# A change to a kernel

A Trainium2 kernel in raw Bass for eight cores. Each change is traced through the code before it is run; then its result is given, and at the end why.

## The inputs

From the reference program:

~~~python
D_MODEL = 1024
BATCH = 1
SEQ = 512
DEPTH = 1
HEAD_DIM = 128
GDN_HEADS = 4
GDN_QK = GDN_HEADS * HEAD_DIM
GDN_V = GDN_HEADS * HEAD_DIM
GDN_CONV = 4
GDN_CHUNK = 64
NSA_HEADS = 4
NSA_KV_GROUPS = 1
NSA_HPG = NSA_HEADS // NSA_KV_GROUPS
NSA_Q = NSA_HEADS * HEAD_DIM
NSA_KV = NSA_KV_GROUPS * HEAD_DIM
CMP_LEN = 32
CMP_STRIDE = 16
SLC_BLOCK = 64
SLC_TOPK = 16
WINDOW = 512
NSA_Q_BLOCK = 64
FORCE_SCORE = 1.0e4
MEM_LEN = 256
XA_HEADS = 4
XA_HEAD_DIM = D_MODEL // XA_HEADS
D_FF = ((8 * D_MODEL // 3 + 255) // 256) * 256
ROPE_THETA = 10000.0
LN_EPS = 1e-5
RMS_EPS = 1e-6
NEG = -1.0e30
ATTN_SCALE = HEAD_DIM ** -0.5
DN_ALPHA = (2 * DEPTH) ** 0.25
DN_BETA = (8 * DEPTH) ** -0.25
IN_SPLITS = (3 * GDN_QK, GDN_V, GDN_HEADS, GDN_HEADS, NSA_Q, 6 * NSA_KV, 3 * NSA_HEADS, D_MODEL, D_MODEL)
N_IN = sum(IN_SPLITS)
kernel_name = "hybrid_gdn_nsa_deepnorm_block"
~~~

The reference program's inputs, by name, type and shape, before any split over the cores:

~~~text
x: float32 [1, 512, 1024]
mem: float32 [1, 256, 1024]
positions: int32 [1, 512]
w_in: float32 [1, 1024, 5396]
gdn_conv_w: float32 [1, 4, 1536]
gdn_a_log: float32 [1, 4]
gdn_dt_bias: float32 [1, 4]
gdn_norm_w: float32 [1, 128]
cmp_pos_k: float32 [1, 32, 128]
cmp_pos_v: float32 [1, 32, 128]
cmp_k_w1: float32 [1, 4096, 128]
cmp_k_w2: float32 [1, 128, 128]
cmp_v_w1: float32 [1, 4096, 128]
cmp_v_w2: float32 [1, 128, 128]
w_up_gdn: float32 [1, 512, 1024]
w_up_nsa: float32 [1, 512, 1024]
w_mix_out: float32 [1, 1024, 1024]
ln1_g: float32 [1, 1024]
ln1_b: float32 [1, 1024]
xa_wq: float32 [1, 1024, 1024]
xa_wk: float32 [1, 1024, 1024]
xa_wv: float32 [1, 1024, 1024]
xa_wo: float32 [1, 1024, 1024]
ln2_g: float32 [1, 1024]
ln2_b: float32 [1, 1024]
ffn_w_gate: float32 [1, 1024, 2816]
ffn_w_up: float32 [1, 1024, 2816]
ffn_w_down: float32 [1, 2816, 1024]
ln3_g: float32 [1, 1024]
ln3_b: float32 [1, 1024]
~~~

## The kernel

This version passes the check below. Parts that the changes do not touch are left out, as marked.

~~~python
from contextlib import ExitStack
import numpy as np
import concourse.bass as bass
from concourse import mybir
F32 = mybir.dt.float32
F32R = mybir.dt.float32r
I32 = mybir.dt.int32
ALU = mybir.AluOpType
ACT = mybir.ActivationFunctionType
AX_X = mybir.AxisListType.X
NCORES = 8
P = 128
S, D, ML = 512, 1024, 256
T = S // NCORES
OWN = S - T
KD = D // P
R = S // P
H = 4
HD = 128
XH = 4
XD = D // XH
# ... lines 22 to 34 left out
COL_QG, COL_K, COL_V, COL_Z = 0, H * HD, 2 * H * HD, 3 * H * HD
COL_A = 4 * H * HD
COL_QN = COL_A + 2 * H
COL_KV6 = COL_QN + H * HD
COL_GN = COL_KV6 + 6 * HD
COL_GA = COL_GN + 3 * H
COL_GB = COL_GA + D
C_IDENT, C_UPPER, C_ONES, C_PAIR, C_LEVEL = 0, P, 2 * P, 3 * P, 4 * P
C_MASK = C_LEVEL + 2 * P
C_CMPADD, C_CMPVALID = C_MASK + S, C_MASK + S + 32
C_SEL = C_CMPVALID + 32
C_ALPHA = C_SEL + 64
C_INVF, C_SGN, C_EPSQ, C_EPSRMS, C_EPSLN = (C_ALPHA + P + n for n in range(5))
C_GROUPS = C_ALPHA + P + 5
C_VEC, C_DTB, C_ALOG = C_GROUPS + 20, C_GROUPS + 20 + 113, C_GROUPS + 20 + 117
C_HALF = C_ALOG + 4
C_NORMS = C_HALF + 4
C_ROWS = C_NORMS + 2 * P
# ... lines 53 to 59 stand in the diff
ROUND = 12582912.0
PI_SAFE = 3.1415925
# ... lines 62 to 69 stand in the diff
N_RING_STREAM = PLACE["ff", 0]
NRING = 6
FRESH = {("cmp", 1): 6, ("upb", 0): 7, ("mix", 0): 8, ("xq", 1): 9, ("xq", 2): 10, ("xq", 3): 11, ("xk", 0): 12, ("xk", 1): 13,
         ("xk", 2): 14, ("xk", 3): 15, ("xv", 0): 16, ("xv", 1): 17, ("xv", 2): 18, ("xv", 3): 19, ("ff", 11): 20}
HELD = {("ff", 12): ("upa", 0)}
NSLOT = NRING + len(FRESH)
def slots_in_order():
    slot, before, oldest = [], [], 0
    for n, load in enumerate(STREAM):
        if n < NRING or load in FRESH:
            slot.append(n if n < NRING else FRESH[load])
            before.append(None)
        elif load in HELD:
            slot.append(slot[PLACE[HELD[load]]])
            before.append(None)
        else:
            if STREAM[oldest] in HELD.values():
                oldest += 1
# ... lines 88 to 103 left out
def build(nc, xT, x_own, pos, w_abg, stream, ffn_main, ffn_rest, ffn_down, w2, memT, table, out):
    ctx = ExitStack()
    with ctx:
# ... lines 107 to 110 left out
        def reg(name, shape, at_kb, dt=F32):
            n = 4 * int(np.prod(shape[1:]))
            assert base + int(at_kb * KB) + n <= nc.sbuf_usable_end, (name, at_kb)
            return nc.alloc_sbuf_tensor_at(name, shape, dt, offset=base + int(at_kb * KB))
# ... lines 115 to 127 left out
        BT = AT + 48
        kvT = reg("kvT", [P, 2 * H, S], BT)
        nsaT = reg("nsaT", [P, 6, S], BT + 16)
        GT = BT + 28
# ... lines 132 to 136 left out
        XT = GT + 40
        Xinv = reg("Xinv", [P, H, S], XT)
        Yinv = reg("Yinv", [P, H, S], XT + 8)
        diag = reg("diag", [P, 512], XT + 16)
        diag_t = reg("diag_t", [P, 512], XT + 18)
        blkA = reg("blkA", [P, BLK * (BLK + 1)], GT)
        blkX = reg("blkX", [P, BLK * (BLK + 1)], GT + 2)
        blkZ = reg("blkZ", [P, 64], XT + 26)
        Yodd = reg("Yodd", [P, H, 2, P], XT + 16)
        Zodd = reg("Zodd", [P, H, 2, 2, T], XT + 20)
        A2Todd = reg("A2Todd", [P, 2, H, R, T], AT)
        Xodd = reg("Xodd", [P, H, R, T], AT + 16)
        Zlast = reg("Zlast", [P, H, R, T], XT + 20)
        wTneg = reg("wTneg", [P, H, S], XT + 16)
        state = reg("state", [P, H, HD], XT)
        vnew = reg("vnew", [P, H, HD], XT + 2)
        state_dec = reg("state_dec", [P, H, HD], XT + 4)
        xraw = reg("xraw", [P, KD, S], XT)
        rope_t = [reg(f"rope_t{n}", [P, S], XT + 16 + 2 * n) for n in range(4)]
        pads = reg("pads", [P, 4, S + 16], XT)
        squared = reg("squared", [P, R, P], XT + 8.5)
        sums = reg("sums", [P, R, P], GT + 8)
        sums_r = reg("sums_r", [P, R * P], GT + 10, F32R)
        pick_r = reg("pick_r", [P, H, P], GT + 12, F32R)
        g_rows = reg("g_rows", [P, P], GT + 14)
        rope_w = reg("rope_w", [P, S], XT + 20.5)
        posi = reg("posi", [P, S], GT, I32)
        zeros = reg("zeros", [P, 256], GT + 24)
        abg_w = reg("abg_w", [P, KD, 32], GT + 8)
        abgT = reg("abgT", [P, S], GT + 20)
        blk = reg("blk", [P, 2, CMP_LEN, 32], XT + 8)
        pn = reg("pn", [P, 4, S], AT + 8)
        pT = reg("pT", [P, 2, R, 2 * P], AT + 16)
        vn = reg("vn", [P, 2, S], AT + 24)
        gA = reg("gA", [P, 512], AT + 28)
        gB = reg("gB", [P, 512], AT + 30)
        xown = reg("xown", [P, 512], XT + 6)
        qraw = reg("qraw", [P, 512], XT + 16)
        znraw = reg("znraw", [P, 512], XT + 18)
        qrT = ktail[:, :, (R - 1) * P:(R - 1) * P + T + GDN_CONV - 1]
        znT = kdec[:, :, 0:P]
        qT, q_t, qrn, qn = (reg(name, [P, H, T], XT + 20 + n) for n, name in enumerate(("qT", "q_t", "qrn", "qn")))
        q_dec = reg("q_dec", [P, H, T], AT + 35)
        zT = reg("zT", [P, H, T], AT + 36)
        qnT = reg("qnT", [P, H, T], XT + 25)
        q_t2 = reg("q_t2", [P, H, T], AT + 38)
        attn = reg("attn", [P, H, T], AT + 34)
        expq = reg("expq", [P, H, T], XT + 25)
# ... lines 185 to 189 left out
        vcmp = reg("vcmp", [32, HD], AT + 32.5)
        pc = reg("pc", [P, 2, 32], AT + 33)
        pcT = reg("pcT", [32, 2 * P], AT + 39)
        w2s = reg("w2s", [P, 2, HD], XT + 24)
        o_sq = reg("o_sq", [P, H, T], AT + 39)
        obT = reg("obT", [P, H, T], AT + 38)
        gain_rows = reg("gain_rows", [P, 512], XT + 6)
# ... lines 197 to 200 left out
        xqH = reg("xqH", [P, 512], XT + 24)
# ... lines 202 to 204 left out
        qkH = reg("qkH", [P, XH, 512], XT)
        pmT = reg("pmT", [P, KD, ML], XT)
        qkT = reg("qkT", [P, KD, XH, T], AT + 28)
        px = reg("px", [P, 2, ML], BT + 26)
        pxT = reg("pxT", [P, 2, ML], XT + 24)
        silu_t = reg("silu_t", [P, FH], XT)
        hH = reg("hH", [P, FH], AT + 29.5)
        SLOT_AT = [RT + 8 * n for n in range(NRING)] + [BT + 8, BT, AT + 40, AT, BT + 16, 9.25, GT + 8, GT + 32, GT + 16, GT + 24,
                                                        XT + 8, XT + 16, AT + 8, AT + 16, GT]
# ... lines 214 to 234 left out
        pb = [banks[:, n, :] for n in range(8)]
# ... lines 236 to 246 left out
        x_hi, x_lo, w_hi, w_lo, win_ps, win_out = (sem(k) for k in ("x_hi", "x_lo", "w_hi", "w_lo", "win_ps", "win_out"))
        act_chain, dve_chain = sem("act_chain"), sem("dve_chain")
        abg_loaded, abg_t, abg_tcopied, abg_ps, abg_copied = (
            sem(k) for k in ("abg_loaded", "abg_t", "abg_tcopied", "abg_ps", "abg_copied"))
        rope_arg, rope_act, rope_done = sem("rope_arg"), sem("rope_act"), sem("rope_done")
        pads_zero, conv_done, kv_silu = sem("pads_zero"), sem("conv_done"), sem("kv_silu")
# ... lines 253 to 256 left out
        qrn_done, q_l2, qdec_done = (sem(k) for k in ("qrn_done", "q_l2", "qdec_done"))
        win_roped, blk_done, hc4_done, h_ps, h_done, kc_done, vs_ps, vs_done = (sem(k) for k in (
            "win_roped", "blk_done", "hc4_done", "h_ps", "h_done", "kc_done", "vs_ps", "vs_done"))
        gcb_ps, dmin_done, expq_done, dexp_done, dmask_done, kq_ps, attn_done, kk_ps, a2_done = (sem(k) for k in (
            "gcb_ps", "dmin_done", "expq_done", "dexp_done", "dmask_done", "kq_ps", "attn_done", "kk_ps", "a2_done"))
# ... lines 262 to 279 left out
        def used(name, i):
            return sum(load[0] != "win" for load in STREAM[:PLACE[name, i] + 1])
        def head(h, n=P):
            return slice(h * n, (h + 1) * n)
        def chunk(c):
            return slice(c * P, (c + 1) * P)
# ... lines 286 to 309 left out
        def _(sp):
            def load(n):
                name, i = STREAM[n]
                if BEFORE[n] is not None:
                    old, old_i = STREAM[BEFORE[n]]
                    if old == "win":
# ... lines 316 to 326 left out
            sp.dma_start(slots[0][:, 0:D], stream[0][:, 0:D]).then_inc(first_loaded, 16)
# ... lines 328 to 330 left out
            sp.dma_start(slots[0][:, D:2 * D], stream[0][:, D:2 * D]).then_inc(slot_loaded[0], 16)
# ... lines 332 to 340 left out
            loads(("q", 0), ("cmp", 1))
            sp.wait_ge(v_tps, H)
            loads(("cmp", 1), ("upb", 0))
            sp.wait_ge(kq_ps, 1)
            loads(("upb", 0), ("mix", 0))
            sp.wait_ge(win_ps, N_WIN)
# ... lines 347 to 367 left out
            sp.wait_ge(s_ps, 6)
            load(PLACE["ff", 11])
            sp.wait_ge(pm_ps, 4)
            loads(("ff", 12), ("down", 0))
            for j in range(JF):
                load(PLACE["down", j])
            for p in range(2):
                sp.wait_ge(ln_done, 4 + p + 1)
                sp.dma_start(out[:, part(p)], xn[:, part(p)]).then_inc(out_stored, 16)
            sp.wait_ge(out_stored, 32)
        @block.gpsimd
        def _(pool):
            for part_of_x in range(4):
                pool.wait_ge(x_loaded[part_of_x], 16)
            pool.tensor_copy(xo[:, :, :], xraw[:, :, OWN - GDN_CONV + 1:S]).then_inc(own_cut, 1)
            def w_low(n):
                pool.wait_ge(w_hi, n + 1)
                at = SLOT[PLACE["win", n // 2]]
# ... lines 386 to 397 stand in the diff
            pool.wait_ge(win_ps, N_WIN)
            pool.wait_ge(a2_done, H)
            for l in (4, 5):
                pool.tensor_copy(A2Todd[:, l % 2, :, :, :].rearrange("p h c (q b) -> p (h c q) b", b=1 << l),
                                 odd(A2T.rearrange("p h s -> p (h s)"), l)).then_inc(a2_odd, 1)
            pool.wait_ge(attn_done, 1)
            pool.dma_start(mT[:, :, :], memT).then_inc(mem_loaded, 16)
            pool.wait_ge(z_ps, H * len(LEVELS))
            pool.dma_start(xown[:, :], x_own).then_inc(xown_loaded, 16)
        @block.tensor
        def _(pe):
            mm, turn = nc.tensor.matmul, nc.tensor.transpose
            def ring_wait(name, i):
                n = PLACE[name, i]
                pe.wait_ge(slot_loaded[SLOT[n]], 16 * TURN[n])
                return slots[SLOT[n]]
            def window_gates(i):
                pe.wait_ge(abg_loaded, 16)
# ... lines 416 to 418 left out
                for g in range(4):
                    last = mm(pb[2][head(g, 32), :], abg_w[:, 4 * i + g, :], xraw[:, 4 * i + g, :], start=i == 0, stop=i == 1)
                return last
            def window_step(n, k):
                (hi, lo), c, ps = w_buffers(n), chunk(k), tile_bank(n)
# ... lines 424 to 436 left out
            def window_tile(n):
                pe.wait_ge(w_lo, n + 1)
                if n > 2:
                    pe.wait_ge(win_out, n - 1)
                for k in range(KD):
                    window_step(n, k)
            def half_load(bank, lhsT, name, i, first, last_load):
                w = ring_wait(name, i)
                for k in range(2):
                    for hf in range(2):
                        last = mm(pb[bank][head(hf, T), :], lhsT(2 * i + k), w[:, 1024 * k + 512 * hf:1024 * k + 512 * hf + 512],
# ... lines 448 to 451 left out
            def turn_memory(batch, bank):
# ... lines 453 to 456 left out
                for j in range(4):
                    last = turn(pb[bank][:, chunk(j)], mT[:, 4 * half + j, chunk(m)], ident)
# ... lines 459 to 464 left out
            def residual(bank, old):
                for hf in range(2):
                    mm(pb[bank][head(hf, T), :], alpha[:, head(hf, T)], old[:, :], start=True, stop=False)
            def turn_halves(bank_pair, src, ready, n):
                for p in range(2):
                    pe.wait_ge(ready, 2 * (n - 1) + p + 1)
                    for j in range(2):
                        last = turn(pb[bank_pair[p]][:, chunk(j)], src[:, chunk(2 * p + j)], ident)
# ... lines 473 to 475 left out
            def own_load(name, i):
                if name == "q":
                    w = ring_wait(name, i)
                    for k in range(4):
                        last = mm(pb[4][0:T + GDN_CONV - 1, :], xo[:, 4 * i + k, :], w[:, 512 * k:512 * k + 512],
                                  start=i == 0 and k == 0, stop=i == 1 and k == 3)
                    last.then_inc(ring_used, 1)
                else:
                    half_load({"zn": 5, "ga": 6, "gb": 7}[name], own, name, i, 0, 3)
            def turn_keys(h):
# ... lines 486 to 489 left out
                for c in range(R):
                    last = turn(pb[2 + h % 2][:, chunk(c)], kvT[:, h, chunk(c)], ident)
                last.then_inc(k_ps, 1)
            def turn_values(h):
# ... lines 494 to 496 left out
                for c in range(R):
                    last = turn(pb[2 + h % 2][:, chunk(c)], kvT[:, H + h, chunk(c)], ident)
# ... lines 499 to 504 left out
            def keys_keys(h):
                pe.wait_ge(*((expq_done, 3), (expq_done, 4), (a2_done, 1), (a2_done, 2))[h])
                for c in range(R):
                    last = mm(pb[2 + h % 2][:, chunk(c)], kvT[:, h, chunk(c)], kvT[:, h, chunk(c)], start=True, stop=True)
                last.then_inc(kk_ps, 1)
            def own_turns():
                n = T + GDN_CONV - 1
                pe.wait_ge(own_out, 1)
                for h in range(H):
                    last = turn(pb[4][:, head(h)][:, 0:n], qraw[0:n, head(h)], ident[0:n, 0:n])
                last.then_inc(own_turn_ps, 1)
                pe.wait_ge(own_out, 2)
                for h in range(H):
                    last = turn(pb[5][:, head(h)], znraw[:, head(h)], ident)
                last.then_inc(own_turn_ps, 1)
            def compress(half):
                w = [ring_wait("cmp", 2 * half + n) for n in range(2)]
                for l in range(16):
                    for n in range(2):
                        g = 2 * n + l % 2
                        last = mm(pb[4][head(g, 32), 0:P], blk[:, n, 16 * half + l, :], w[n][:, chunk(l)],
# ... lines 526 to 534 left out
            window_tile(2)
            window_tile(3)
            window_tile(4)
            pe.wait_ge(own_cut, 1)
            own_load("q", 0)
            pe.wait_ge(abg_tcopied, 1)
            pe.wait_ge(cst_loaded, 16)
            for c in range(R):
                mm(pb[3][:, head(c, 20)], abgT[:, chunk(c)], groups, start=True, stop=True)
            mm(pb[3][0:T, 80:100], abgT[:, OWN:S], groups, start=True, stop=True).then_inc(abg_ps, 1)
            window_tile(5)
            own_load("q", 1)
            window_tile(6)
            own_load("zn", 0)
# ... lines 549 to 553 left out
            window_tile(7)
            own_load("zn", 1)
            turn_keys(0)
            turn_keys(1)
            window_tile(8)
            turn_keys(2)
            turn_keys(3)
            own_load("zn", 2)
            own_load("zn", 3)
            window_tile(9)
            turn_values(0)
            turn_values(1)
            own_load("ga", 0)
            turn_values(2)
            turn_values(3)
            own_load("ga", 1)
            own_turns()
            window_tile(10)
            decay_sums(0)
            decay_sums(1)
# ... lines 574 to 602 stand in the diff
                mm(pb[4 + i], q_rows(i % 2), nsaT[:, 4 + i // 2, :], start=True, stop=True).then_inc(s_ps, 1)
            def half_products(n, h):
                for c in range(R):
                    last = mm(pb[5][head(c % 2, T), head(2 * h + c // 2, T)], A2Todd[:, LEVELS[n] % 2, h, c, :],
                              even(Xinv[:, h, chunk(c)], LEVELS[n]), start=True, stop=True)
                last.then_inc(z_ps, 1)
            def turn_odd(n, k, h):
                pe.wait_ge(x_odd, H * n + k + 1)
                for m in range(2):
                    last = turn(pb[h][:, chunk(m)], Xodd[:, h, 2 * m:2 * m + 2, :].rearrange("p c j -> p (c j)"), ident)
                last.then_inc(y_ps, 1)
            def merge(n, k, h):
                pe.wait_ge(yi_done, H * n + k + 1)
                pe.wait_ge(zi_done, H * n + k + 1)
                for m in range(2):
                    last = mm(pb[h][:, chunk(m)], Yodd[:, h, m, :], Zodd[:, h, m, :, :].rearrange("p g j -> p (g j)"),
                              start=True, stop=True)
                last.then_inc(x_ps, 1)
            def turn_branch_values(n):
                pe.wait_ge(own_out, 3 + n)
                for c in range(R):
                    last = turn(pb[6 + n][:, chunk(c)], nsaT[:, 2 + n, chunk(c)], ident)
# ... lines 625 to 631 left out
            pe.wait_ge(win_out, N_WIN)
            for h in range(H):
                turn_odd(0, h, h)
            own_load("gb", 3)
# ... lines 636 to 651 left out
            pe.wait_ge(win_roped, 2)
# ... lines 653 to 657 left out
            for h in range(H):
                pe.wait_ge(xi_done, H + h + 1)
                for c in range(R):
                    last = turn(pb[h][:, chunk(c)], Xinv[:, h, chunk(c)], ident)
                last.then_inc(y_ps, 1)
            pe.wait_ge(kc_done, 3)
            for g in range(2):
                last = mm(pb[6][:, head(g, 32)], q_rows(g), kcmpT[:, :], start=True, stop=True)
            last.then_inc(cs_ps, 1)
            scores(1)
            for h in range(H):
                pe.wait_ge(yi_done, 2 * H + h + 1)
                for c in range(R):
                    last = mm(pb[h][T:P, head(c, T)], A2T[:, h, c * P + T:(c + 1) * P], even(Xinv[:, h, chunk(c)], 6),
# ... lines 672 to 675 left out
            for h in range(H):
                pe.wait_ge(zi_done, 2 * H + h + 1)
                for c in range(R):
                    last = mm(pb[h][0:T, head(c, T)], Zlast[T:P, h, c, :], Yinv[T:P, h, c * P + T:(c + 1) * P],
# ... lines 680 to 683 left out
            for h in range(H):
                pe.wait_ge(yi_done, 3 * H + h + 1)
                for c in range(1, R):
                    last = mm(pb[h][:, chunk(c)], kdec[:, h, chunk(c)], Yinv[:, h, chunk(c)], start=True, stop=True)
                last.then_inc(wt_ps, 1)
            def turn_probs(i):
                pe.wait_ge(s_p, i + 1)
                for k in range(R):
                    last = turn(pb[4 + i][:, chunk(k)], pn[:, i, chunk(k)], ident)
                last.then_inc(pt_ps, 1)
            def v_intra(c):
                if c >= 2:
                    pe.wait_ge(v_done, 2 * (c - 1))
                for h in range(H):
                    last = mm(pb[c % 2][:, head(h)], Yinv[:, h, chunk(c)], vnat[:, h, chunk(c)],
# ... lines 699 to 701 left out
            def branch(b, ks):
                pe.wait_ge(pt_done, 2 * b + 2)
                for k in ks:
                    last = mm(ob, vn[:, b, chunk(k)], pT[:, b, k, :], start=False, stop=(b, k) == (1, R - 1))
# ... lines 706 to 709 left out
            for c in range(R):
                if c:
                    for h in range(H):
                        if h % 2 == 0:
                            pe.wait_ge(st_done, 2 * (c - 1) + h // 2 + 1)
                        last = mm(pb[c % 2][:, head(h)], wTneg[:, h, chunk(c)], state[:, h, :], start=False,
                                  stop=h == H - 1)
                    last.then_inc(v_ps, 1)
                if c == 0:
                    pe.wait_ge(cs_p, 2)
                    for g in range(2):
                        last = turn(pb[3][0:32, chunk(g)], pc[:, g, :], ident)
# ... lines 722 to 727 left out
                if c < R - 1:
                    for h in range(H):
                        if h % 2 == 0:
                            pe.wait_ge(v_done, 2 * c + h // 2 + 1)
                        last = mm(pb[2][:, head(h)], ktail[:, h, chunk(c)], vnew[:, h, :], start=True, stop=True)
# ... lines 733 to 738 left out
            for h in range(H):
                mm(pb[3][:, head(h, T)], state[:, h, :], q_dec[:, h, :], start=h == 0, stop=False)
            pe.wait_ge(v_done, 2 * R)
            for h in range(H):
                last = mm(pb[3][:, head(h, T)], vnew[:, h, :], attn[:, h, :], start=False, stop=h == H - 1)
# ... lines 744 to 756 left out
            def norm_rows(n, v):
                rows = slice(32 * (n - 1), 32 * (n - 1) + KD)
                for j in range(4):
                    for hf in range(2):
                        pick = ident[rows, rows][:, 4 * hf + j:4 * hf + j + 1].to_broadcast([KD, T])
                        last = mm(pb[NORM_BANKS[n - 1][v]][head(hf, T), chunk(j)], pick,
# ... lines 763 to 782 left out
            def turn_qk(h):
                pe.wait_ge(qk_done, h + 1)
                for j in range(4):
                    last = turn(pb[h][:, chunk(j)], qkH[:, h, chunk(j)], ident)
# ... lines 787 to 792 left out
            def turn_px(g):
                pe.wait_ge(s_p, 4 + g + 1)
                for m in range(2):
                    last = turn(pb[7][:, chunk(m)], px[:, g, chunk(m)], ident)
                last.then_inc(pt_ps, 1)
            def mix_memory(g, ks):
                pe.wait_ge(pt_done, 4 + g + 1)
                for k in ks:
                    for m in range(2):
                        at = (k % 2) * ML + g * P
                        last = mm(pb[k // 2][:, at:at + P], mN[:, m, chunk(k)], pxT[:, m, chunk(g)], start=m == 0, stop=m == 1)
# ... lines 804 to 824 left out
            for n in range(4):
                w = ring_wait("xv", n)
                pe.wait_ge(pm_done, n + 1)
                for k in range(2):
                    i = 2 * n + k
                    for c in range(2):
                        for hf in range(2):
                            h = 2 * hf + c
                            last = mm(pb[7][head(hf, T), head(c, XD)], pmT[:, i, head(h, T)],
# ... lines 834 to 839 left out
            for k in range(KD):
                x = xnT[:, k % 4, k // 4, :]
                for i in range(3):
# ... lines 843 to 845 left out
                    if i < 2:
                        for b in range(2):
                            for hf in range(2):
                                last = mm(pb[FF_BANK[i][b]][head(hf, T), :], x, w[:, 1024 * b + 512 * hf:1024 * b + 512 * hf + 512],
                                          start=k == 0, stop=k == KD - 1)
                    else:
                        for u in range(2):
                            for hf in range(2):
                                last = mm(pb[FF_BANK[u][2]][head(hf, T), 0:FB[2]], x,
                                          w[:, 768 * u + 384 * hf:768 * u + 384 * hf + 384], start=k == 0, stop=k == KD - 1)
                    last.then_inc(ring_used, 1)
            for i in range(3):
                pe.wait_ge(ff_done, i + 1)
                for j in range(4 * i, min(4 * i + 4, JF)):
                    last = turn(pb[HT_BANK[i]][:, chunk(j % 4)], hH[:, chunk(j)], ident)
                last.then_inc(ht_ps, 1)
            residual(7, xn)
            for j in range(JF):
# ... lines 864 to 866 left out
                for f in range(2):
                    for hf in range(2):
                        last = mm(pb[7][head(hf, T), :], hT[:, j, f, :],
# ... lines 870 to 874 left out
        def _(act):
# ... lines 876 to 878 left out
            def w_high(n):
                if n >= N_WIN:
                    return
                at = PLACE["win", n // 2]
                if n == 0:
                    act.wait_ge(first_loaded, 16)
                else:
                    act.wait_ge(slot_loaded[SLOT[at]], 16 * TURN[at])
                if n >= 3:
                    act.wait_ge(win_ps, n - 1)
                act.activation(w_buffers(n)[0], slots[SLOT[at]][:, (n % 2) * KD * P:(n % 2 + 1) * KD * P],
                               ACT.Copy).then_inc(w_hi, 1)
            def tile_out(n):
                act.wait_ge(win_ps, n + 1)
                if n < 2 * H:
                    act.wait_ge(pads_zero, 1)
                    if n >= 4:
                        act.wait_ge(conv_done, n - 3)
# ... lines 897 to 903 stand in the diff
                if k == X_PARTS[1]:
                    w_high(1)
                act.wait_ge(x_loaded[sum(k >= first for first in X_PARTS[1:])], 16)
                act.activation(xh[:, k, :], xraw[:, k, :], ACT.Copy).then_inc(x_hi, 1)
            w_high(2)
            w_high(3)
            tile_out(0)
            tile_out(1)
            act.wait_ge(abg_t, 1)
            act.activation(abgT[:, :], pb[2], ACT.Copy).then_inc(abg_tcopied, 1)
            tile_out(2)
            act.wait_ge(cst_loaded, 16)
            act.wait_ge(abg_t, 1)
            act.activation(pick_r[:, :, :], cst[:, C_ROWS + 4:C_ROWS + 8].unsqueeze(2).to_broadcast([P, H, P]), ACT.Copy)\
               .then_inc(pick_done, 1)
            act.wait_ge(rope_arg, 1)
            act.activation(cosT[:, :], rope_t[1][:, :], ACT.Sin).then_inc(rope_act, 1)
            act.activation(sinX[:, :], rope_t[0][:, :], ACT.Sin).then_inc(rope_act, 1)
# ... lines 922 to 924 left out
            act.activation(kvT[:, 0:H, :], kvT[:, 0:H, :], ACT.Silu).then_inc(kv_silu, 1)
# ... lines 926 to 934 left out
            def key_squares(h):
# ... lines 936 to 938 left out
                for c in range(R):
                    u = c * H + h
                    last = act.activation(squared[:, c, :], pb[2 + h % 2][:, chunk(c)], ACT.Square, accum_out=ss[:, u:u + 1])
# ... lines 942 to 959 left out
            act.activation(kvT[:, H:2 * H, :], kvT[:, H:2 * H, :], ACT.Silu).then_inc(kv_silu, 1)
            act.wait_ge(ring_used, used("q", 1))
            act.activation(qraw[0:T + GDN_CONV - 1, :], pb[4][0:T + GDN_CONV - 1, :], ACT.Copy).then_inc(own_out, 1)
            act.wait_ge(ring_used, used("zn", 3))
            act.activation(znraw[:, :], pb[5], ACT.Copy).then_inc(own_out, 1)
            tile_out(9)
            act.wait_ge(own_turn_ps, 1)
            act.wait_ge(kn_done, 2 * H)
            act.activation(qrT, pb[4].rearrange("p (h t) -> p h t", h=H)[:, :, 0:T + GDN_CONV - 1], ACT.Copy).then_inc(own_turned, 1)
            act.wait_ge(own_turn_ps, 2)
            act.activation(znT, pb[5].rearrange("p (h t) -> p h t", h=H), ACT.Copy).then_inc(own_turned, 1)
            tile_out(10)
            for h in range(H):
                act.wait_ge(dmin_done, h + 1)
                act.activation(expq[:, h, :], pb[2 + h % 2][:, OWN:S], ACT.Exp).then_inc(expq_done, 1)
                act.activation(decay[:, h, :], decay[:, h, :], ACT.Exp).then_inc(dexp_done, 1)
            act.wait_ge(conv_done, 2 * H + 1)
            act.activation(qT[:, :, :], qT[:, :, :], ACT.Silu).then_inc(kv_silu, 1)
# ... lines 978 to 983 stand in the diff
            act.activation(qrn[:, :, :], qrn[:, :, :], ACT.Exp, scale=-0.5).then_inc(qrn_done, 1)
            act.wait_ge(a2_done, H)
            for a in range(2):
                out_piece, in_piece = diag_pieces(a)
                act.activation(out_piece, in_piece, ACT.Copy).then_inc(diag_cut, 1)
            tile_out(12)
            act.wait_ge(x_zero, 1)
            act.wait_ge(diag_back, 1)
            for a in range(2):
                out_piece, in_piece = inverse_pieces(a)
                act.activation(out_piece, in_piece, ACT.Copy).then_inc(blk_inv, 1)
            tile_out(13)
            act.wait_ge(ring_used, used("cmp", 3))
            act.activation(hc4[:, :], pb[4][:, 0:P], ACT.Copy).then_inc(hc4_done, 1)
            act.wait_ge(ring_used, used("ga", 3))
            act.activation(gA[:, :], pb[6], ACT.Sigmoid).then_inc(own_out, 1)
            def odd_turned(n, k, h):
                act.wait_ge(y_ps, H * n + k + 1)
# ... lines 1002 to 1004 left out
            act.wait_ge(ring_used, used("gb", 3))
# ... lines 1006 to 1020 left out
            def cmp_exp(g):
                act.wait_ge(cs_sub, g + 1)
                act.activation(pc[:, g, :], pc[:, g, :], ACT.Exp, scale=HD ** -0.5,
                               accum_out=nst[:, 14 + g:15 + g]).then_inc(cs_exp, 1)
            def score_exp(i):
                act.wait_ge(s_max, i + 1)
                act.activation(pn[:, i, :], pn[:, i, :], ACT.Exp, bias=nst[:, i:i + 1], scale=HD ** -0.5,
# ... lines 1028 to 1036 left out
            def probs_turned(i):
                act.wait_ge(pt_ps, i + 1)
                act.activation(pT[:, i // 2, :, chunk(i % 2)], pb[4 + i].rearrange("p (k q) -> p k q", k=R), ACT.Copy)\
# ... lines 1040 to 1052 left out
            act.activation(o_sq[:, :, :], pb[1][:, 0:H * T].rearrange("p (h t) -> p h t", h=H), ACT.Sqrt,
                           scale=1.0 / HD, bias=eps_rms).then_inc(orn_done, 1)
# ... lines 1055 to 1094 left out
            for g in range(2):
# ... lines 1096 to 1099 left out
                act.activation(pxT[:, :, chunk(g)], pb[7][:, 0:ML].rearrange("p (m q) -> p m q", m=2),
# ... lines 1101 to 1117 left out
        def _(dve):
            ch = Chain(dve, dve_chain)
            dve.memset(zeros[:, :], 0.0).then_inc(zeroed, 1)
            def w_low(n):
                dve.wait_ge(w_hi, n + 1)
                hi, lo = w_buffers(n)
                dve.tensor_tensor(lo, slots[SLOT[PLACE["win", n // 2]]][:, (n % 2) * D:(n % 2 + 1) * D], hi.bitcast(F32),
                                  ALU.subtract).then_inc(w_lo, 1)
            w_low(0)
            for k in range(KD):
                if k == X_PARTS[1]:
                    w_low(1)
                dve.wait_ge(x_hi, k + 1)
                dve.tensor_tensor(xl[:, k, :], xraw[:, k, :], xh[:, k, :].bitcast(F32), ALU.subtract).then_inc(x_lo, 1)
            w_low(2)
# ... lines 1133 to 1150 left out
            def conv(n):
                dve.wait_ge(win_out, n + 1)
                col = H + n
                ch.link(dve.tensor_scalar(kvT[:, n, :], pads[:, n % 4, 13:13 + S], vecT[:, col:col + 1], None, ALU.mult))
                for tap in range(1, GDN_CONV):
                    c = 3 * H * tap + col
                    ins = dve.scalar_tensor_tensor(out=kvT[:, n, :], in0=pads[:, n % 4, 13 + tap:13 + tap + S],
                                                   scalar=vecT[:, c:c + 1], in1=kvT[:, n, :], op0=ALU.mult, op1=ALU.add)
# ... lines 1159 to 1164 left out
            dve.tensor_scalar(sinX[:, :], sinX[:, :], sgn, None, ALU.mult).then_inc(rope_done, 1)
# ... lines 1166 to 1190 left out
            ch.link(dve.reciprocal(gsig, gsig))
            conv(5)
            dve.wait_ge(gc_ps, 1)
            dve.tensor_copy(gcgl, pb[2][:, 0:32]).then_inc(gc_done, 1)
            dve.wait_ge(gc_done, 1)
            dve.tensor_tensor(etail, gcgl[:, 16:32], gcgl[:, 0:16], ALU.subtract).then_inc(gc_done, 1)
            dve.tensor_tensor(sums[:, :, :], pb[2][:, P:2 * P].unsqueeze(1).to_broadcast([P, R, P]),
                              cst[:, C_ROWS:C_ROWS + R].unsqueeze(2).to_broadcast([P, R, P]), ALU.mult).then_inc(sums_made, 1)
            conv(6)
            dve.wait_ge(sums_hi, 1)
            lower = slice(P // 2, P)
            dve.tensor_tensor(sums_r[lower, :], sums.rearrange("p c i -> p (c i)")[lower, :], sums_r[lower, :].bitcast(F32),
                              ALU.subtract).then_inc(sums_lo, 1)
            conv(7)
            def rope(x3, cosb, sinb, t, done):
                n2 = P // 2
                ch.do(dve.tensor_tensor(t[0:n2], x3[n2:P], sinb(n2, P), ALU.mult))
                ch.link(dve.tensor_tensor(t[n2:P], x3[0:n2], sinb(0, n2), ALU.mult))
# ... lines 1209 to 1215 stand in the diff
            def per_unit(v, h):
                return v.rearrange("p (c h) -> p c h", h=H)[:, :, h:h + 1].to_broadcast([P, R, P])
            dve.wait_ge(scal_act, 6)
            for h in range(H):
                dve.wait_ge(ss_done, h + 1)
                ps = units(pb[2 + h % 2])
                dve.tensor_tensor(units(kdec[:, h, :])[:, 1:R], ps[:, 1:R], per_unit(egc, h)[:, 1:R], ALU.mult).then_inc(kn_done, 1)
                dve.tensor_tensor(units(ktail[:, h, :])[:, 0:R - 1], ps[:, 0:R - 1], per_unit(etail, h)[:, 0:R - 1],
                                  ALU.mult).then_inc(kn_done, 1)
# ... lines 1225 to 1242 stand in the diff
                    ins = dve.tensor_tensor(qT[:, :, :], qT[:, :, :], q_t[:, :, :], ALU.add)
                    if tap < GDN_CONV - 1:
                        ch.link(ins)
                    else:
                        ins.then_inc(conv_done, 1)
            own_conv()
# ... lines 1249 to 1259 stand in the diff
                    u = c * H + h
# ... lines 1261 to 1268 stand in the diff
                dve.wait_ge(dmask_done, h + 1)
                dve.wait_ge(kk_ps, h + 1)
                for c in range(R):
                    u = c * H + h
                    last = dve.scalar_tensor_tensor(out=A2T[:, h, chunk(c)], in0=pb[2 + h % 2][:, chunk(c)],
                                                    scalar=beta[:, u:u + 1], in1=decay[:, h, chunk(c)], op0=ALU.mult, op1=ALU.mult)
                last.then_inc(a2_done, 1)
            def inverse_of_blocks():
                half_of = [cst[:, C_HALF + n:C_HALF + n + 1] for n in range(4)]
                dve.wait_ge(a2_done, H)
                for a in (2, 3):
                    ch.do(dve.tensor_copy(*diag_pieces(a)))
                dve.wait_ge(qrn_done, 1)
                dve.tensor_tensor(qn[:, :, :], qT[:, :, :], qrn[:, :, :], ALU.mult).then_inc(q_l2, 1)
                ch.wait()
                dve.wait_ge(diag_cut, 2)
                ch.link(dve.transpose(diag_t[:, :], diag[:, :]))
                pieces = diag_t.rearrange("p (i b j) -> p b i j", b=2, j=BLK)
# ... lines 1287 to 1339 left out
            dve.wait_ge(win_ps, N_WIN)
# ... lines 1341 to 1343 left out
            dve.wait_ge(kq_ps, 1)
# ... lines 1345 to 1347 left out
            dve.tensor_tensor(q_dec[:, :, :], qn[:, :, :], expq[:, :, :], ALU.mult).then_inc(qdec_done, 1)
            def masked(i):
# ... lines 1350 to 1352 left out
                dve.tensor_scalar(nst[:, i:i + 1], nst[:, 24 + i:25 + i], -HD ** -0.5, None, ALU.mult).then_inc(s_max, 1)
# ... lines 1354 to 1368 left out
            def spread(n, h):
                dve.wait_ge(z_ps, H * n + H)
                dve.tensor_tensor(Zodd[:, h, :, :, :],
                                  pb[5][:, chunk(h)].rearrange("p (n j) -> p n j", n=2).unsqueeze(2).to_broadcast([P, 2, 2, T]),
# ... lines 1373 to 1402 left out
            for g in range(2):
                ch.link(dve.tensor_tensor(pc[:, g, :], pb[6][:, head(g, 32)], cmpadd, ALU.add))
# ... lines 1405 to 1419 left out
            for c in range(R):
# ... lines 1421 to 1423 left out
                for p in range(2):
                    two = slice(2 * p, 2 * p + 2)
                    dve.tensor_tensor(vnew[:, two, :], pb[c % 2][:, part(p)].rearrange("p (h d) -> p h d", h=2),
                                      beta[:, c * H + 2 * p:c * H + 2 * p + 2].unsqueeze(2).to_broadcast([P, 2, HD]),
                                      ALU.mult).then_inc(v_done, 1)
                if c < R - 1:
# ... lines 1430 to 1438 left out
                    if c < R - 2:
                        dve.wait_ge(st_done, 2 * c + 2)
                        ch.link(dve.tensor_tensor(state_dec[:, :, :], state[:, :, :],
                                                  egl[:, (c + 1) * H:(c + 2) * H].unsqueeze(2).to_broadcast([P, H, HD]), ALU.mult))
# ... lines 1443 to 1502 left out
def constant_table(core, vecs, dt_bias, a_log, norms):
# ... lines 1504 to 1506 left out
    for v, a in enumerate(norms):
        rows, at = 32 * (v // 2), C_NORMS + P * (v % 2)
        t[rows:rows + KD, at:at + P] = a.reshape(KD, P)
# ... lines 1510 to 1522 left out
    before = S - (core + 1) * T
    key, own = np.arange(S)[None, :], OWN + i % T
    t[:, C_MASK:C_MASK + S] = np.where((key <= own) & (key >= before), 0.0, NEG)
    n = np.arange(32)[None, :]
    valid = (CMP_STRIDE * n >= before) & (CMP_STRIDE * n + CMP_LEN - 1 <= own) & (n < N_CMP)
    t[:, C_CMPADD:C_CMPADD + 32] = np.where(valid, 0.0, NEG)
    t[:, C_CMPVALID:C_CMPVALID + 32] = valid
    s = np.arange(64)[None, :]
    t[:, C_SEL:C_SEL + 64] = (i // 64 == s // 32) & (i % 32 == s % 32)
    t[:, C_ALPHA:C_ALPHA + P] = ALPHA * (i == j)
    t[:, C_GROUPS:C_GROUPS + 20] = i % 32 == np.arange(20)[None, :]
    half = P // 2
    inv = np.float32(10000.0) ** (-np.arange(half, dtype=np.float32) / np.float32(half))
    t[:, C_INVF] = np.concatenate([inv, inv])
    t[:, C_SGN] = np.where(np.arange(P) < half, 1.0, -1.0)
    t[:, C_EPSQ], t[:, C_EPSRMS], t[:, C_EPSLN] = RMS_EPS * P, RMS_EPS, LN_EPS
    return t
def in_halves(a):
    return np.ascontiguousarray(np.concatenate([a[:, :D // 2], a[:, D // 2:]], axis=0))
def weight_stream(w_in, cmp_k_w1, cmp_v_w1, w_up_gdn, w_up_nsa, w_mix_out, xa_wq, xa_wk, xa_wv, xa_wo):
# ... lines 1543 to 1549 stand in the diff
    zn = np.concatenate([w_in[:, COL_Z:COL_Z + H * HD], w_in[:, COL_QN:COL_QN + H * HD]], axis=1)
    cmp = np.stack([cmp_k_w1, cmp_v_w1]).reshape(2, 2, 16, P, P).transpose(1, 0, 3, 2, 4).reshape(4, P, 2048)
    loads = {"win": window, "q": q, "zn": rows(zn), "ga": rows(w_in[:, COL_GA:COL_GA + D]),
             "gb": rows(w_in[:, COL_GB:COL_GB + D]), "cmp": cmp, "upb": rows(w_up_nsa), "upa": rows(w_up_gdn),
             "mix": rows(w_mix_out), "xq": rows(xa_wq), "xk": rows(xa_wk.T), "xv": rows(xa_wv), "xo": rows(xa_wo)}
    return np.ascontiguousarray(np.stack([loads[name][i] for name, i in STREAM[:N_RING_STREAM]]))
def kernel(x, mem, positions, w_in, gdn_conv_w, gdn_a_log, gdn_dt_bias, gdn_norm_w, cmp_pos_k, cmp_pos_v,
           cmp_k_w1, cmp_k_w2, cmp_v_w1, cmp_v_w2, w_up_gdn, w_up_nsa, w_mix_out, ln1_g, ln1_b,
           xa_wq, xa_wk, xa_wv, xa_wo, ln2_g, ln2_b, ffn_w_gate, ffn_w_up, ffn_w_down, ln3_g, ln3_b):
    import concourse.bacc as bacc
    from concourse.bass_utils import run_bass_kernel_spmd
    x, mem, positions, w_in = (np.asarray(a) for a in (x, mem, positions, w_in))
    w = w_in[0]
    stream = weight_stream(w, *(np.asarray(a)[0] for a in (cmp_k_w1, cmp_v_w1, w_up_gdn, w_up_nsa, w_mix_out, xa_wq, xa_wk,
                                                           xa_wv, xa_wo)))
    gate, up, down = (np.asarray(a)[0] for a in (ffn_w_gate, ffn_w_up, ffn_w_down))
    halves = [a.reshape(KD, P, 2, FH) for a in (gate, up)]
    wide = np.stack([a[..., 0:1024].reshape(KD, P, 2, 2, 512).transpose(0, 1, 3, 2, 4) for a in halves], axis=1)
    ffn_main = np.ascontiguousarray(wide.reshape(2 * KD, P, 2048))
    ffn_rest = np.ascontiguousarray(np.stack([a[..., 1024:] for a in halves], axis=2).reshape(KD, P, 4 * FB[2]))
    ffn_down = np.ascontiguousarray(down.reshape(2, JF, P, D).transpose(1, 2, 0, 3).reshape(JF, P, 2 * D))
    logits = np.concatenate([w[:, COL_A:COL_A + 2 * H], w[:, COL_GN:COL_GN + 3 * H]], axis=1)
    norms = [np.asarray(a)[0] for a in (ln1_g, ln1_b, ln2_g, ln2_b, ln3_g, ln3_b)]
    shared = {
        "w_abg": np.ascontiguousarray(np.pad(logits, ((0, 0), (0, 12))).reshape(KD, P, 32).transpose(1, 0, 2)),
        "stream": stream, "ffn_main": ffn_main, "ffn_rest": ffn_rest, "ffn_down": ffn_down,
        "w2": np.ascontiguousarray(np.stack([np.asarray(cmp_k_w2)[0], np.asarray(cmp_v_w2)[0]], axis=1)),
        "memT": np.ascontiguousarray(mem[0].T.reshape(KD, P, ML).transpose(1, 0, 2)),
    }
    vecs = np.concatenate([np.asarray(gdn_conv_w)[0].reshape(-1, P), np.asarray(cmp_pos_k)[0], np.asarray(cmp_pos_v)[0],
                           np.asarray(gdn_norm_w)], axis=0)
    in_maps = []
    for core in range(NCORES):
        end = (core + 1) * T
        window = np.zeros((S, D), x.dtype)
# ... lines 1585 to 1587 left out
        in_maps.append({
            "xT": np.ascontiguousarray(window.T.reshape(KD, P, S).transpose(1, 0, 2)),
# ... lines 1590 to 1595 left out
    out = nc.dram_tensor("out", (P, D // 2), F32, kind="ExternalOutput").ap()
# ... lines 1597 to 1599 left out
    for core in range(NCORES):
# ... lines 1601 to 1603 left out
~~~

## The check

Each version is built for the chip and then run in the instruction-level simulator with its race detector on. The run must end, and the outputs must be finite and agree with the reference within bounds. A version can fail by a data race, a semaphore race, a deadlock, NaN or inf, wrong values, a read of memory that it has not written, or a refusal by the build. The simulator fills memory that was never written with NaN and refuses most reads of bytes that still belong to an earlier tile.

## Change 1, to the kernel above

~~~diff
--- before.py
+++ after.py
@@ -53,7 +53,7 @@
 C_END = C_ROWS + 8
 BLK = 16
 LEVELS = (4, 5, 6)
-NSA_AT = (4, 5, 0, 1, 2, 3)
+NSA_AT = (0, 1, 4, 5, 2, 3)
 TWO_PI = 6.283185307179586
 PI_1, PI_2 = 6.28125, 0.0019350051879882812
 PI_3 = TWO_PI - PI_1 - PI_2
@@ -62,8 +62,8 @@
 N_WIN = 14
 X_PARTS = (0, 2, 5, 7, 8)
 STREAM = [("win", 0), ("win", 1), ("win", 2), ("q", 0), ("win", 3), ("q", 1), ("zn", 0), ("zn", 1), ("win", 4), ("zn", 2),
-          ("zn", 3), ("win", 5), ("ga", 0), ("ga", 1), ("ga", 2), ("win", 6), ("ga", 3),
-          ("gb", 0), ("gb", 1), ("cmp", 0), ("cmp", 1), ("cmp", 2), ("cmp", 3), ("gb", 2), ("gb", 3)]
+          ("zn", 3), ("win", 5), ("ga", 0), ("ga", 1), ("ga", 2), ("ga", 3), ("gb", 0), ("cmp", 0), ("cmp", 1), ("win", 6),
+          ("gb", 1), ("cmp", 2), ("cmp", 3), ("gb", 2), ("gb", 3)]
 STREAM += [(name, i) for name, loads in (("upb", 2), ("upa", 2), ("mix", 4), ("xq", 4), ("xk", 4),
                                          ("xv", 4), ("xo", 4), ("ff", 3 * KD), ("down", JF)) for i in range(loads)]
 PLACE = {load: n for n, load in enumerate(STREAM)}
@@ -386,12 +386,13 @@
                 pool.tensor_tensor(wlo[:, n % 2, :], slots[at][:, (n % 2) * KD * P:(n % 2 + 1) * KD * P],
                                    whi[:, n % 2, :].bitcast(F32), ALU.subtract).then_inc(w_lo, 1)
             pool.wait_ge(w_lo, 3)
-            for n in range(3, N_WIN - 1):
+            for n in range(3, N_WIN - 2):
                 w_low(n)
             for h in range(H):
                 pool.wait_ge(dexp_done, h + 1)
                 pool.affine_select(out=decay[:, h, :], in_=decay[:, h, :], compare_op=ALU.is_ge, fill=0.0,
                                    base=0, pattern=[[0, R], [1, P]], channel_multiplier=-1).then_inc(dmask_done, 1)
+            w_low(N_WIN - 2)
             w_low(N_WIN - 1)
             pool.wait_ge(conv_done, 2 * H)
             pool.memset(Xinv[:, :, :], 0.0).then_inc(x_zero, 1)
@@ -574,29 +575,29 @@
             own_load("ga", 2)
             decay_sums(2)
             decay_sums(3)
+            own_load("ga", 3)
             window_tile(11)
             pe.wait_ge(own_turned, 2)
             pe.wait_ge(sq_done, 1)
             mm(pb[5][:, 0:H * T], ones, q_t.rearrange("p h t -> p (h t)"), start=True, stop=True).then_inc(sq_ps, 1)
             keys_keys(0)
             keys_keys(1)
-            own_load("ga", 3)
             own_load("gb", 0)
-            keys_keys(2)
-            keys_keys(3)
-            window_tile(12)
-            own_load("gb", 1)
-            pe.wait_ge(q_l2, 1)
-            pe.wait_ge(qrn_done, 1)
-            for h in range(H):
-                last = mm(pb[5][:, head(h, T)], kvT[:, h, chunk(R - 1)], qn[:, h, :], start=True, stop=True)
-            last.then_inc(kq_ps, 1)
             pe.wait_ge(own_turned, 1)
             pe.wait_ge(blk_done, 5)
             compress(0)
-            window_tile(13)
+            keys_keys(2)
+            keys_keys(3)
+            own_load("gb", 1)
             compress(1)
             own_load("gb", 2)
+            window_tile(12)
+            pe.wait_ge(q_l2, 1)
+            pe.wait_ge(qrn_done, 1)
+            for h in range(H):
+                last = mm(pb[5][:, head(h, T)], kvT[:, h, chunk(R - 1)], qn[:, h, :], start=True, stop=True)
+            last.then_inc(kq_ps, 1)
+            window_tile(13)
             def q_rows(g):
                 return qnT[:, 2 * g:2 * g + 2, :].rearrange("p h t -> p (h t)")
             def scores(i):
@@ -897,7 +898,7 @@
                     act.activation(pads[:, n % 4, 16:16 + S], tile_bank(n), ACT.Copy).then_inc(win_out, 1)
                 else:
                     act.activation(nsaT[:, NSA_AT[n - 2 * H], :], tile_bank(n), ACT.Copy).then_inc(win_out, 1)
-                if n > 1:
+                if 1 < n < N_WIN - 4:
                     w_high(n + 2)
             w_high(0)
             for k in range(KD):
@@ -978,6 +979,8 @@
             act.wait_ge(kv_silu, 3)
             act.activation(q_t[:, :, :], qT[:, :, :], ACT.Square).then_inc(sq_done, 1)
             tile_out(11)
+            w_high(N_WIN - 2)
+            w_high(N_WIN - 1)
             act.wait_ge(sq_ps, 1)
             ch.link(act.activation(qrn[:, :, :], pb[5][:, 0:H * T].rearrange("p (h t) -> p h t", h=H), ACT.Ln,
                                    scale=float(HD), bias=eps_q))
@@ -1209,7 +1212,7 @@
                 ch.link(dve.tensor_tensor(x3, x3, cosb, ALU.mult))
                 dve.tensor_tensor(x3, x3, t, ALU.add).then_inc(done, 1)
             def rope_keys(i):
-                dve.wait_ge(win_out, 2 * H + i + 1)
+                dve.wait_ge(win_out, 2 * H + 2 + i + 1)
                 if i:
                     dve.wait_ge(win_roped, i)
                 rope(nsaT[:, 4 + i, :], cosT[:, :], lambda a, b: sinX[a:b, :], rope_w[:, :], win_roped)
@@ -1225,18 +1228,14 @@
             ch.link(dve.tensor_scalar(beta, ss, RMS_EPS, None, ALU.add))
             ch.link(dve.tensor_tensor(beta, beta, s_eb, ALU.mult))
             ch.link(dve.reciprocal(beta, beta))
-            dve.wait_ge(rope_done, 1)
-            rope_keys(0)
             dve.wait_ge(scal_act, 7)
             for h in range(H):
                 dve.wait_ge(v_tps, h + 1)
                 dve.tensor_tensor(units(vnat[:, h, :]), units(pb[2 + h % 2]), per_unit(vscale, h), ALU.mult).then_inc(vn_done, 1)
-            rope_keys(1)
             def own_conv():
                 def tap_of(tap):
                     return vecT[:, 3 * H * tap:3 * H * tap + H].unsqueeze(2).to_broadcast([P, H, T])
                 dve.wait_ge(own_turned, 1)
-                dve.wait_ge(win_roped, 2)
                 ch.link(dve.tensor_tensor(qT[:, :, :], qrT[:, :, 0:T], tap_of(0), ALU.mult))
                 for tap in range(1, GDN_CONV):
                     ch.link(dve.tensor_tensor(q_t[:, :, :], qrT[:, :, tap:tap + T], tap_of(tap), ALU.mult))
@@ -1249,11 +1248,13 @@
             nv = GDN_CONV * 3 * H
             dve.memset(blk[:, :, :, N_CMP:32], 0.0).then_inc(blk_done, 1)
             def blocks(n):
-                dve.wait_ge(win_out, 2 * H + 2 + n + 1)
+                dve.wait_ge(win_out, 2 * H + n + 1)
                 for a in range(2):
                     seg = nsaT[:, n, :].rearrange("p (m l) -> p l m", l=CMP_STRIDE)[:, :, a:a + N_CMP]
                     place = vecT[:, nv + 32 * n + 16 * a:nv + 32 * n + 16 * a + 16].unsqueeze(2).to_broadcast([P, 16, N_CMP])
                     dve.tensor_tensor(blk[:, n, 16 * a:16 * a + 16, 0:N_CMP], seg, place, ALU.add).then_inc(blk_done, 1)
+            blocks(0)
+            blocks(1)
             for h in range(H):
                 dve.wait_ge(gcb_ps, h + 1)
                 for c in range(R):
@@ -1261,8 +1262,9 @@
                     last = dve.tensor_scalar(decay[:, h, chunk(c)], pb[2 + h % 2][:, chunk(c)], gcgl[:, u:u + 1], 0.0,
                                              ALU.subtract, ALU.min)
                 last.then_inc(dmin_done, 1)
-            blocks(0)
-            blocks(1)
+            dve.wait_ge(rope_done, 1)
+            rope_keys(0)
+            rope_keys(1)
             def level(l):
                 return const(C_LEVEL + (l - 4) * P).rearrange("p (g j) -> p g j", g=2)
             for h in range(H):
@@ -1543,7 +1545,7 @@
     def rows(w):
         k = w.shape[0] // P
         return w.reshape(k // 2, 2, P, D).transpose(0, 2, 1, 3).reshape(k // 2, P, 2 * D)
-    kv6 = w_in[:, COL_KV6:COL_KV6 + 6 * HD].reshape(D, 6, HD)[:, [2, 4, 0, 1, 3, 5]].reshape(D, 6 * HD)
+    kv6 = w_in[:, COL_KV6:COL_KV6 + 6 * HD].reshape(D, 6, HD)[:, [0, 1, 2, 4, 3, 5]].reshape(D, 6 * HD)
     window = np.concatenate([w_in[:, COL_K:COL_V + H * HD], kv6], axis=1)
     window = window.reshape(KD, P, N_WIN // 2, 2, P).transpose(2, 1, 3, 0, 4).reshape(N_WIN // 2, P, 2 * D)
     q = w_in[:, 0:H * HD].reshape(2, 4, P, 512).transpose(0, 2, 1, 3).reshape(2, P, 2048)
~~~

### Trace

1. The hunks, in order.
 - `NSA_AT` becomes (0,1,4,5,2,3): the nsaT rows that window tiles 8 to 13 land in.
 - `STREAM`: ga3, gb0, cmp0 and cmp1 move before win6; ring slots shift.
 - Pool: `w_low(12)` moves after the four `affine_select` calls.
 - PE: ga3 precedes tile 11; compress, keys_keys, gb1, gb2, tile 12 and kq are reordered.
 - ACT `tile_out`: `w_high(n + 2)` only for n = 2 to 9; `w_high(12)` and `w_high(13)` follow `tile_out(11)`.
 - DVE `rope_keys`: waits on win_out 11 and 12 instead of 9 and 10.
 - DVE: the rope_done wait, both `rope_keys` and own_conv's `win_roped` 2 wait leave their old places.
 - DVE `blocks`: waits on win_out 9 and 10, runs before the dmin loop; `rope_keys` runs after that loop.
 - Host `kv6`: column order [0,1,2,4,3,5].

2. Do the host order and `NSA_AT` still agree? Formerly tile 8 carried kv 2 to row 4, tile 9 kv 4 to row 5, tile 10 kv 0 to row 0, tile 11 kv 1 to row 1. Now tile 8 carries kv 0 to row 0, tile 9 kv 1 to row 1, tile 10 kv 2 to row 4, tile 11 kv 4 to row 5. Tiles 12 and 13 still carry 3 and 5 to rows 2 and 3. The content of each row is unchanged.

3. Does the stream order match consumption? The PE consumes ga2, ga3, gb0, cmp0 and cmp1 in `compress(0)`, gb1, cmp2 and cmp3, gb2, gb3. Without window loads, the stream lists the same sequence, so `used(...)` keeps its meaning. The total stays at 25 loads. Slots: ga0 takes zn0's, ga3 takes zn2's, gb0 zn3's, cmp0 win5's; cmp1 is fresh slot 6; win6 takes ga0's, gb1 ga1's, cmp2 ga2's, cmp3 ga3's, gb2 gb0's, gb3 cmp0's. Each predecessor is consumed before the PE needs the new load. Slot 6 lies at BT+8, over the value half of kvT, and still follows `sp.wait_ge(v_tps, H)`. The rest of the slot assignment is left out.

4. Can the window pipeline stall? `tile_out(9)` issues `w_high(11)`; Pool's loop ends with `w_low(11)`, and tile 11 runs. After `tile_out(11)` win_ps is at least 12, which satisfies `w_high(12)` (needs 11) and `w_high(13)` (needs 12). Pool's `w_low(12)` follows the masks, which need `dexp_done` up to 4; ACT gives these before `tile_out(11)`. The PE's `keys_keys(2)` needs `a2_done` 1, thus the masks, `kk_ps` and, by DVE program order, `rope_keys(1)`, thus win_out 12. Tile 11 precedes all of this on the PE. No cycle appears.

5. Do the PE banks hold? `compress(0)` writes bank 4 after `pe.wait_ge(own_turned, 1)`, set by the copy that empties it into qrT. It also waits for `blk_done` 5, which is one memset plus four adds. kq writes bank 5 after `qrn_done`, behind the `Ln` that reads bank 5. ACT reads bank 4 for hc4 after `used("cmp", 3)`. These close.

6. Is blk free when `blocks(0)` runs earlier? blk is 2·32·32·4 = 8192 bytes at XT+8 to XT+16. The earlier owners of these bytes are the last 0.25 KiB of pads, squared at XT+8.5, and xraw. DVE itself ran the last conv on pads and waited for `ss_done` of every head, behind the ACT squares. The xraw readers precede through own_cut, the q loads and own_turned. The nsaT rows 0 and 1 read are covered by win_out 9 and 10. This closes.

7. Who else owns the scratch of the moved `rope_keys`? It calls `rope(nsaT[:, 4 + i, :], cosT[:, :], ..., rope_w[:, :], win_roped)`, and rope writes `t[0:n2]` and `t[n2:P]`, all 512 columns. `rope_w = reg("rope_w", [P, S], XT + 20.5)` covers 2 KiB, XT+20.5 to XT+22.5. The queries come from `reg(name, [P, H, T], XT + 20 + n)`, with 4·64·4 = 1024 bytes each: qT at XT+20 to 21, q_t at 21 to 22, qrn at 22 to 23. So rope_w covers heads 2 and 3 of qT, all of q_t, and half of qrn. These are fixed addresses that the diff leaves alone.

8. What kept them apart? Both `rope_keys` came before `own_conv`, which held `dve.wait_ge(win_roped, 2)`. The diff removes that wait and places the rope calls after the dmin loop. Now `own_conv` writes qT and raises `conv_done` to 2H+1, then blocks, dmin and rope_keys(0) run on DVE. Is qT dead by then? ACT still does Silu in place on qT, then `act.activation(q_t[:, :, :], qT[:, :, :], ACT.Square)`; the PE reads q_t for the norm sums; later DVE reads qT in `tensor_tensor(qn[:, :, :], qT[:, :, :], qrn[:, :, :], ALU.mult)`, inside `inverse_of_blocks`, after the a2 loop. qT is live across both rope calls.

9. Does anything order ACT's Silu against rope_keys(0)? DVE passes rope_keys(0) on win_out 11, raised by `tile_out(10)`. In ACT's order that is followed by the four pairs of Exp, the conv_done wait, and only then Silu and Square. For the last head DVE raises `dmin_done` 4, and ACT needs that value to start its last two Exps, after which Silu follows. DVE goes straight from the same increment through `rope_done` to rope_keys(0), with no wait on `kv_silu` 3 or `sq_done`. The write of rope_w and the Silu read and write of qT are therefore unordered. The ACT and DVE queues are separate, and the Trainium skill's overview says engines synchronise only through semaphores.

10. For rope_keys(1), win_out 12 puts ACT past Silu and Square, but the PE's `mm(pb[5][:, 0:H * T], ones, q_t...)` follows tile 11 and nothing shown orders DVE behind it. ACT's Ln into qrn after `sq_ps` is likewise unordered with that rope write at XT+22 to 22.5. Even in a lucky order, heads 2 and 3 of qT hold rope scratch when qn is formed, giving wrong query values.

11. Forecast: layout, stream, pipeline and banks agree in the printed lines. The failing access is DVE's rope_w write against ACT's qT and q_t accesses, unordered on every schedule, so the race detector should report it. The wrong values that would also follow come only at the end of the run. A data race is expected first.

Verdict before the run: it fails with a data race (chance of passing: 3 in 100).

### Result

The version failed with a data race.

~~~text
RaceCondition: Single-core race (core 0)
READ(qT_108) without proper synchronization with prior op WRITE(rope_w_94) which is DVE instruction #117, but this READ is only synchronized with DVE instructions through #116.
Prior Instruction I-2466 : DVE TensorTensor wait:S[win_out]>=11 out=[dt.float32@rope_w_94_set:[[512, 64], [1, 512]]] in=[dt.float32@nsaT_61_set+198656:[[3072, 64], [1, 512]], dt.float32@sinX_52_set+32768:[[512, 64], [1, 512]]] op=AluOpType.mult  update:S[dve_chain]++1
Current Instruction I-2056 : ACT Activation wait:S[conv_done]>=9 out=[dt.float32@qT_108_set:[[256, 128], [1, 256]]] in=[dt.float32@qT_108_set:[[256, 128], [1, 256]], 0, 1, 0] func=ActivationFunctionType.Silu  update:S[kv_silu]++1
~~~

## Trying a fix

Steps 7 to 9 found this: I-2466 is the first multiply of rope_keys(0), on win_out 11, and I-2056 is the Silu on qT, on conv_done 9. A repair must separate the buffers; XT+16 is free because own_turned 1 retired qraw and diag waits for a2_done.

~~~diff
--- before.py
+++ after.py
@@ -160,5 +160,5 @@
         pick_r = reg("pick_r", [P, H, P], GT + 12, F32R)
         g_rows = reg("g_rows", [P, P], GT + 14)
-        rope_w = reg("rope_w", [P, S], XT + 20.5)
+        rope_w = reg("rope_w", [P, S], XT + 16)
         posi = reg("posi", [P, S], GT, I32)
         zeros = reg("zeros", [P, 256], GT + 24)
~~~

The 2 KiB of rope_w end at XT+18, below qT, q_t and qrn, which also closes step 10. Its earlier owner qraw is read by the PE before own_turned 1, for which own_conv waits; diag is written after a2_done reaches 4, raised behind both rope calls. The risk is a buffer of a left-out line at XT+16, or a second fault in the reordered loads, banks or waits that the race hid. Chance of passing: 80 in 100.

The patched version passed the check.

The run confirms that with `rope_w` at XT+16 the check passes, and so that no second fault it detects was hidden; the patched version was not run on a chip. The patch cures the fault by separating the bytes, adds no wait and gives up no part of the change. That XT+16 is free rests partly on left-out lines, a risk the forecast named. A wait on `kv_silu` alone would not do, because qn still needs qT. The try's "must separate the buffers" is too strict: both rope calls could instead come after DVE has formed qn, when qT, q_t and qrn have been read (not run). Putting them back before `own_conv` would not do, since win_out 12 comes from `tile_out(11)`, which ACT reaches only after `conv_done` 9. The try also leaves out `rope_t[0]`, which lies at XT+16 too. The printed `Sin` that reads it comes before the copy that raises own_turned 1 in ACT's queue.

## Why change 1 failed

The rule is that two engines which touch the same bytes, at least one of them writing, need an order between them that rests on semaphores; the Trainium skill's overview says that engines synchronise only through semaphores. Before the change both `rope_keys` calls preceded `own_conv`, which held `dve.wait_ge(win_roped, 2)`, so the scratch was dead before qT was written.

A chip would be harmed: `rope_keys(1)` writes scratch over qT after the Silu and before qn reads it (not run).

The trace in hindsight. The forecast was right. Step 9 decided it: the unordered pair it named is the pair in the message. Step 7's byte ranges recount correctly. Step 3 relied on left-out lines of `slots_in_order`, and step 5's bank claims on a left-out `tile_bank`; both raise no fault, and the patched version supports them in the simulator. The further overlaps of step 10, with q_t and qrn, were not reported; they come from the same address, and the patch removes them too.

To carry over. When a change moves an engine's work later and drops a wait beside it, compare the fixed byte range of its scratch with every buffer that has become live meanwhile, and find what orders each such pair: a semaphore across engines, and a write that comes only after the last read of data still needed. Where that data must stay live, the scratch needs other bytes.
